# A change to a kernel

A Trainium2 kernel in raw Bass. Each change is traced through the code before it is run; then its result is given, and at the end why.

## The inputs

From the reference program:

~~~python
D_MODEL = 1024
BATCH = 1
SEQ = 256
DEPTH = 2
N_CONV_LAYERS = DEPTH // 2
N_MLA_LAYERS = DEPTH - N_CONV_LAYERS
CONV_WIDTH = 3
V_HEAD_DIM = 128
N_HEADS = D_MODEL // V_HEAD_DIM
QK_NOPE_DIM = 128
QK_ROPE_DIM = 64
KV_LORA_RANK = D_MODEL // 4
Q_LORA_RANK = 3 * D_MODEL // 8
D_FF = -(-8 * D_MODEL // (3 * 256)) * 256
ROPE_THETA = 10000.0
RMS_EPS = 1e-6
Q_BLOCK = 128
DEPTH_2 = 1
EPS = 1e-6
GRID_W = 64
D_MIX = D_MODEL
GLA_HEADS = 4
GLA_DK = 64
GLA_DV = 128
GLA_KEY_WIDTH = GLA_HEADS * GLA_DK
GLA_WIDTH = GLA_HEADS * GLA_DV
GLA_GATE_RANK = 16
GLA_GATE_NORM = 16.0
GLA_CHUNK = 64
ATT_HEADS = 8
ATT_KV_HEADS = 2
ATT_HEAD_DIM = 64
ATT_WIDTH = ATT_HEADS * ATT_HEAD_DIM
ATT_KV_WIDTH = ATT_KV_HEADS * ATT_HEAD_DIM
N_GROUPS = 8
EXPERTS_PER_GROUP = 8
N_EXPERTS = N_GROUPS * EXPERTS_PER_GROUP
TOP_K = 2
D_EXPERT = 512
MOE_BLOCK = 128
D_IN = 2336
_drawn_inputs = setup_inputs
def setup_inputs(seed=0):
    out = dict(first_inputs(seed))
    for name, value in second_inputs(seed + 1).items():
        if name != "x":
            out[name + "_2"] = value
    return out
def setup_inputs(seed=0):
    import zlib
    import numpy as np
    out = dict(_drawn_inputs(seed))
    spreads = {}
    factors = {'conv_ffn_norm_g': 3.571,
     'kv_norm_g': 6.471,
     'kv_latent_norm_g': 5.748,
     'mla_norm_g': 8.0,
     'mla_q_norm_g': 8.0,
     'mla_ffn_norm_g': 3.34,
     'gla_up_fwd_bias_2': 3.766,
     'gla_up_bwd_bias_2': 4.036,
     'gla_out_gain_2': 4.461,
     'q_norm_gain_2': 3.543,
     'k_norm_gain_2': 4.444,
     'att_out_gain_2': 4.831,
     'norm2_gain_2': 2.947,
     'b_group_2': 8.0,
     'b_expert_2': 7.219,
     'final_gain_2': 2.826}
    for name, (base, spread) in spreads.items():
        noise = np.random.default_rng([zlib.crc32(name.encode()), seed]).standard_normal(out[name].shape)
        drawn = base * np.exp(spread * noise) if base else spread * noise
        out[name] = __import__('jax').numpy.asarray(drawn.astype(out[name].dtype))
    for name, factor in factors.items():
        out[name] = (out[name] * factor).astype(out[name].dtype)
    return out
~~~

## The kernel

This version passes the check below. Parts that the changes do not touch are left out, as marked.

~~~python
import concourse.bass as bass
from concourse import mybir
import numpy as np
F32 = mybir.dt.float32
F32R = mybir.dt.float32r
I32 = mybir.dt.int32
U32 = mybir.dt.uint32
ALU = mybir.AluOpType
ACT = mybir.ActivationFunctionType
AX = mybir.AxisListType.X
P = 128
T = 256
TT = T // P
D = 1024
# ... lines 15 to 17 left out
JC = D // 256
JF = DFF // 256
HEADS = 8
NOPE = 128
ROPE = 64
VD = 128
QR = 384
KVR = 256
GH, DK, DV, CH = 4, 64, 128, 64
NCH = T // CH
AH, AKV, AD = 8, 2, 64
NG, EPG = 8, 8
NE = NG * EPG
# ... lines 31 to 74 left out
        at, n = CONST[name]
# ... lines 76 to 87 left out
    for tt in range(TT):
# ... lines 89 to 91 left out
        at = CONST["ax_cos"][0] + 32 * tt
        c[:, at:at + 32] = np.cos(ang)
        at = CONST["ax_sin"][0] + 32 * tt
# ... lines 95 to 99 left out
def program(nc, a, consts_d, out):
    sems, chained = {}, {}
    def s(name):
        name = chained.get(name, name)
        if name not in sems:
            sems[name] = nc.alloc_semaphore(name)
        return sems[name]
# ... lines 107 to 133 left out
    def mark(name, n):
        sem, base = stages.get(name, (name, 0))
        return s(sem), base + n
# ... lines 137 to 167 left out
    at = nc.lookup_mloc(x_slots).addr
# ... lines 169 to 171 left out
    work = sb("work", [P, WORK])
# ... lines 173 to 180 left out
    ps = nc.alloc_psum_tensor("ps", [P, 8, 512], F32)
# ... lines 182 to 184 left out
    def const(name):
        at, n = CONST[name]
        return cst[:, at:at + n]
    ident = const("ident")
    def col(name, i=0):
        return pcol[:, ROWS[name] + i:ROWS[name] + i + 1]
    def wk(at, n):
        assert at + n <= WORK
        return work[:, at:at + n]
    def bank(b, n=512, at=0):
        return ps[:, b, at:at + n]
    def num(u, i=None):
        return u if i is None else i * RAW + u
    def load(sp, u, unit, i=None):
# ... lines 199 to 202 left out
    def load_pair(sp, q, unit):
# ... lines 204 to 207 left out
        sp.dma_start(pair_part(q, 1)[1], unit[0]).then_inc(s(f"raw_full{(U_WOUT + q) % RAW}"), 16)
    def pair_hi(act, q):
        u = U_WOUT + q
        act.wait_ge(s(f"raw_full{u % RAW}"), 16 * (u // RAW + 1))
        act.activation(pair_part(q, 0)[0], pair_part(q, 1)[1], ACT.Copy).then_inc(s("hi_done"), 1)
# ... lines 213 to 216 left out
    def split_hi(act, u, n, i=None):
# ... lines 218 to 221 left out
        act.activation(w_split[:, u % SPLIT, 0, 0:n], raw[:, u % RAW, 0:n], ACT.Copy).then_inc(s("hi_done"), 1)
    def split_lo(dve, u, n, i=None):
        dve.wait_ge(s("hi_done"), num(u + 1, i))
        dve.tensor_tensor(w_split[:, u % SPLIT, 1, 0:n], raw[:, u % RAW, 0:n],
                          w_split[:, u % SPLIT, 0, 0:n].bitcast(F32), ALU.subtract).then_inc(s("raw_read"), 1)
    def lo_half(dve, u, half):
        n = size[u] // 2
        at = slice(n * half, n * half + n)
        dve.wait_ge(s("hi_done"), u + 1)
        return dve.tensor_tensor(w_split[:, u % SPLIT, 1, at], raw[:, u % RAW, at], w_split[:, u % SPLIT, 0, at].bitcast(F32), ALU.subtract)
# ... lines 232 to 247 left out
    def early_hi(act, u, part, parts):
        at = early_cols(part, parts)
        landed, done = (s(f"early{u}_{part}"), s("early_hi")) if part + 1 < parts else (s(f"raw_full{u}"), s("hi_done"))
        act.wait_ge(landed, 16)
        act.activation(w_split[:, u, 0, at], early_raw(u, part, parts), ACT.Copy).then_inc(done, 1)
    def early_lo(dve, u, part, parts):
        at = early_cols(part, parts)
# ... lines 255 to 260 left out
        dve.tensor_tensor(w_split[:, u, 1, at], early_raw(u, part, parts), w_split[:, u, 0, at].bitcast(F32), ALU.subtract)            .then_inc(done, 1)
# ... lines 262 to 273 left out
    def keep_busy(pe, n, b):
        for _ in range(n):
            pe.matmul(bank(b), zeros[:, :], zeros[:, None, :].broadcast_to([P, 4, P]), start=True, stop=True, skip_group_check=True)
# ... lines 277 to 301 left out
    def by_token(pe, u, outs, x, chunks, k, c, n, first, last_unit, cols=None, i=None, between=None, ready=None, tiles=range(TT)):
        unit_ready(pe, u, i)
        hi, lo = weights(u, k, c)
        for tt in tiles:
# ... lines 306 to 324 left out
        for g, (tt, part) in enumerate(HALVES):
# ... lines 326 to 334 left out
    def turn_left(pe, prev, tag):
        pe.wait_ge(*mark(f"{prev}_h", 2))
# ... lines 337 to 341 left out
    def turn_right(pe, prev, tt):
        pe.wait_ge(*mark(f"{prev}_h", 3 + tt))
# ... lines 344 to 360 left out
    def clear_acc(pe, prev=None):
        if prev is not None:
            pe.wait_ge(*mark(f"{prev}_h", 4))
        for tt in range(TT):
# ... lines 365 to 368 left out
    def packed(name, q):
        return a[name][bass.ds(q, 1)].rearrange("a p n -> p (a n)"), a[name].shape[2]
    def conv_unit(kind, j):
        return packed("conv_units", 4 * j + kind)
# ... lines 373 to 379 stand in the diff
    for j in range(JC):
        for q in range(4):
            size[4 * j + q] = UNIT
    for u in range(U_FFN1, U_MLA):
# ... lines 384 to 392 left out
    def ahead_hi(act, u):
        split_hi(act, u + SPLIT, size[u + SPLIT])
    def ahead_lo(dve, u):
        split_lo(dve, u + SPLIT, size[u + SPLIT])
    zeros = sb("zeros", [P, P], F32R)
    sel = sb("sel", [P, TT, P])
# ... lines 399 to 403 left out
    def dve_step(dve, ins):
        steps["dve"] += 1
        ins.then_inc(s("dve_steps"), 1)
        dve.wait_ge(s("dve_steps"), steps["dve"])
# ... lines 408 to 414 left out
    def turn_rows(pe, prev, tag, tt, ks):
        pe.wait_ge(*mark(f"{prev}_h", 1 if tt == 0 else 2 + ks[0] // 4))
# ... lines 417 to 420 left out
    def first_rows(pe, prev, tag):
        return lambda: turn_rows(pe, prev, tag, 0, range(KD))
    def sum_half(dve, prev, q, units_done):
        tt, part = HALVES[q]
        if q < 3:
            dve.wait_ge(*mark(f"{prev}_acc", q + 1))
        else:
            dve.wait_ge(s("used"), units_done)
        cs = slice(512 * part, 512 * part + 512)
# ... lines 430 to 437 stand in the diff
        operand_dve(dve, tag, NORM_BANKS, gain, dst, pairs=[1])
        lo_half(dve, split, 1).then_inc(s("raw_read"), 1)
        operand_dve(dve, tag, NORM_BANKS, gain, dst, pairs=[2, 3])
    def squares_act(act, prev, tag, tt):
        act.wait_ge(*mark(f"{prev}_h", 3 + tt))
        square(act, tag, tt, tt)
    def next_stage_act(act, prev, ssq_tag, tag, psum_tag, gain, dst):
        operand_act(act, tag, psum_tag, NORM_BANKS, gain, dst, pairs=[0, 1])
        squares_act(act, prev, ssq_tag, 0)
        operand_act(act, tag, psum_tag, NORM_BANKS, gain, dst, pairs=[2, 3])
        squares_act(act, prev, ssq_tag, 1)
    def both_rstd_dve(dve, tag):
        dve.wait_ge(*mark(f"{tag}_ssq", 2))
        dve.tensor_scalar(small[:, 2:4], small[:, 0:2], 1.0 / D, EPS, ALU.mult, ALU.add).then_inc(s("all_mean"), 1)
        dve.wait_ge(*mark(f"{tag}_rstd", 1))
    def both_rstd_pool(pool, tag, at=4):
        pool.wait_ge(*mark(f"{tag}_mean", 1))
        pool.tensor_tensor(small[:, at:at + 2], small[:, 2:4], const("half")[:, 0:1].broadcast_to([P, 2]), ALU.pow).then_inc(s("all_rstd"), 1)
# ... lines 456 to 458 left out
        for tt in range(TT):
# ... lines 460 to 463 left out
        for tt in range(TT):
# ... lines 465 to 503 left out
    def conv_pe(pe):
        for j in range(JC):
# ... lines 506 to 521 left out
            if j == 1:
                pe.wait_ge(s("rb"), rb_turns["cv"])
# ... lines 524 to 533 left out
    def conv_act(act):
# ... lines 535 to 544 left out
        for j in range(JC):
            u = conv_first_unit(j)
            def a_hi():
                act.wait_ge(s("cv_y"), 2 * j + 2)
                if j >= 2:
                    act.wait_ge(s("used"), conv_out_unit(j - 2) + 1)
                act.activation(aT_hi[:, j % 2].rearrange("p f t -> p (f t)"), wk(CV + 2048, 512), ACT.Copy)\
                    .then_inc(s("cv_ahi"), 1)
# ... lines 553 to 555 left out
            act.activation(wk(CV, 512), bank(conv_bank(j, 0)), ACT.Copy).then_inc(s("cv_c"), 1)
            ahead_hi(act, u)
            if j == 0:
                for tt in range(TT):
# ... lines 560 to 570 stand in the diff
                rope_tables_act(act)
    def conv_out_unit(j):
        return U_CONV + (4 * j + 6 if j < JC - 1 else N_CONV - 1)
    def conv_dve(dve):
        dve.wait_ge(s("pcol"), 16)
        for part in range(4):
            dve.wait_ge(*mark("cvx_hi", part + 1))
            for k in (2 * part, 2 * part + 1):
                last = dve.scalar_tensor_tensor(xT_lo[:, k, :], x_cols(k), col("conv_norm", k), xT_hi[:, k, :].bitcast(F32),
                                                ALU.mult, ALU.subtract)
# ... lines 581 to 586 left out
        for j in range(JC):
# ... lines 588 to 600 left out
            ahead_lo(dve, u)
# ... lines 602 to 606 left out
            if j == 0:
                both_rstd_dve(dve, "cv")
                dve.wait_ge(s("ident_loaded"), 16)
                rstd_rows_dve(dve, "cv", 4)
                ahead_lo(dve, u + 1)
# ... lines 612 to 617 stand in the diff
            each(lambda f: dve.scalar_tensor_tensor(t1[f], z[f][:, 1:T + 1], w[f][1], t0[f], ALU.mult, ALU.add))
            each(lambda f: dve.scalar_tensor_tensor(t0[f], z[f][:, 2:ZP], w[f][2], t1[f], ALU.mult, ALU.add))
            each(lambda f: dve.tensor_tensor(t0[f], t0[f], rb[:, :], ALU.mult))
            if j:
                ahead_lo(dve, u + 1)
# ... lines 623 to 626 left out
                dve.tensor_tensor(wk(CV + 2048 + f * T, T), bank(conv_bank(j, 2), T, f * T), t0[f], ALU.mult)\
                    .then_inc(s("cv_y"), 1)
            if j == ROWS_AT:
                gain = pcol[:, ROWS["norm1"]:ROWS["norm1"] + KD]
# ... lines 631 to 637 stand in the diff
                ahead_lo(dve, u + 3)
            if j == ROWS_AT:
                rope_tables_dve(dve)
    FG = 4096
    def ffn_pe(pe, n, base):
        t = f"ffn{n}"
        prev, after = (("cv", "mla"), ("mla", "n1"))[n - 1]
        def up(u, parity, i=None, ready=None):
            if ready is not None:
                by_channel_first(pe, u, 2 * parity, xT, prev, ready)
# ... lines 648 to 668 left out
    def ffn_act(act, n, base, prev, gain):
# ... lines 670 to 675 left out
        def a_hi(slot_j, jj, used, i=None):
            act.wait_ge(s(f"{t}_a"), jj)
            if used is not None:
                act.wait_ge(s("used"), num(used, i))
            act.activation(aT_hi[:, slot_j].rearrange("p f t -> p (f t)"), wk(FG + 512, 512), ACT.Copy)\
                .then_inc(s(f"{t}_ahi"), 1)
# ... lines 682 to 741 left out
    def rstd_pool(pool, tag, at, n):
        pool.wait_ge(*mark(f"{tag}_mean", 1))
        pool.tensor_tensor(small[:, at + n:at + 2 * n], small[:, at:at + n],
                           const("half")[:, 0:1].broadcast_to([P, n]), ALU.pow).then_inc(s("all_rstd"), 1)
    CL, CQ, KPE = 0, 512, 1280
# ... lines 747 to 756 left out
    def rope_tables_dve(dve):
# ... lines 758 to 762 left out
        for tt in range(TT):
# ... lines 764 to 774 left out
        dve.tensor_scalar(ang, ang, -1.0, float(np.pi / 2), ALU.mult, ALU.add).then_inc(s("angles"), 1)
# ... lines 776 to 790 left out
    def mla_pe(pe):
# ... lines 792 to 806 left out
        def latents(q, tiles=range(TT)):
            return by_token(pe, u + 2 + q, [[bank(6, 320)], [bank(7, 320)]], xT, range(4 * q, 4 * q + 4), 4, 320, 320,
                            q == 0, q == 1, ready="mlax_lo", tiles=tiles)
        latents(0).then_inc(s("used"), 1)
        latents(1, [0])
        pe.wait_ge(s("latents"), 1)
        for c in range(3):
            for tt in range(TT):
                last = pe.transpose(bank(2 + c // 2, P, (c % 2) * T + tt * P), wk(CQ + QR * tt + c * P, P), ident)
            if c:
                last.then_inc(s("lat_T"), 1)
        latents(1, [1]).then_inc(s("used"), 1)
        def plain_queries(unit, b, heads):
            unit_ready(pe, unit)
# ... lines 821 to 826 stand in the diff
        def rotary_queries(unit, b):
            unit_ready(pe, unit)
            hi, lo = weights(unit, 3, ROPE * HEADS)
            for tt in range(TT):
# ... lines 831 to 836 stand in the diff
            hi, lo = weights(unit, 2, 1024)
            for hh in range(4):
                for k in range(2):
                    cs = slice(256 * hh, 256 * hh + NOPE)
# ... lines 841 to 855 stand in the diff
                for tt in range(TT):
                    last = pe.transpose(bank(4 + half, P, c * T + tt * P), wk(QPE + 512 * tt + 256 * half + c * P, P), ident)
            last.then_inc(s("qpe_T"), 1)
        def scores(pair):
# ... lines 860 to 877 left out
        def head(t):
            if t % 2 and t + 1 < HEADS:
                scores((t + 1) // 2)
            if 1 <= t <= HEADS:
                v = t - 1
                pe.wait_ge(s("probs"), v + 1)
                if v:
                    pe.wait_ge(s("pt_read"), v)
                for q in range(3):
                    last = pe.transpose(bank(2, P, q * P), wk(PB + 384 * (v % 2) + q * P, P), ident)
                last.then_inc(s("probs_T"), 1)
            if t >= 2:
                v = t - 2
                pe.wait_ge(s("pt_read"), v + 1)
                if v:
                    pe.wait_ge(s("at_lo"), v)
                o = T * (v % 2)
                pt = wk(PT + 384 * (v % 2), 384)
                pe.matmul(bank(3, T, o), wk(VV + VD * v, VD), pt[:, 0:T], start=True, stop=False, skip_group_check=True)
                pe.matmul(bank(3, P, o + P), wk(VV + 1024 + VD * v, VD), pt[:, T:384], start=False, stop=True, skip_group_check=True)\
                    .then_inc(s("att"), 1)
        def out_unit(q, tiles=range(TT)):
            pe.wait_ge(s("at_lo"), 2 * q + 2)
            if q == 3:
                return by_token_last(pe, u + 13, xT, [6, 7], "mla", "ffn2")
# ... lines 903 to 925 stand in the diff
        scores(0)
        plain_queries(u + 8, 4, 2).then_inc(s("used"), 1)
        head(1)
        pe.wait_ge(s("qn_read"), 3)
# ... lines 930 to 938 stand in the diff
                    pe.wait_ge(s("v_read"), 2)
                head(4 + 2 * q + tt)
                out_unit(q, [tt])
        out_unit(3)
    def mla_act(act):
        u = U_MLA
        next_stage_act(act, "ffn1", "mla", "mlaq", "mla_T", lambda k: col("mla_norm", k), xS)
        ahead_hi(act, u - 1)
        operand_act(act, "mlax", "mla_T", NORM_BANKS, lambda k: col("kv_norm", k), xT, also="mlaq_lo")
        def latent_squares(units, b, n, at):
            act.wait_ge(s("used"), units)
# ... lines 950 to 962 left out
        def queries_read(done, first, heads, b):
            act.wait_ge(*done)
            act.activation(wk(QN + T * first, T * heads), ps[:, b:b + heads // 2, :].rearrange("p b n -> p (b n)"), ACT.Copy).then_inc(s("qn_read"), 1)
        def keys_read(q, b):
            act.wait_ge(s("keys"), q + 1)
            act.activation(wk(KN + 1024 * q, 1024), ps[:, b:b + 2, :].rearrange("p b n -> p (b n)"), ACT.Copy).then_inc(s("kn_read"), 1)
        def rotated_read(half):
            act.wait_ge(s("qpe_T"), half + 1)
            act.activation(wk(QPT + 512 * half, 512), bank(4 + half), ACT.Copy).then_inc(s("qpt"), 1)
        def head(t):
            if t < HEADS:
                m = 32 + 8 * (t % 2)
                act.wait_ge(s("smax"), t + 1)
                if t >= 2:
                    act.wait_ge(s("probs_T"), t - 1)
                for tt, (c0, n) in enumerate(((0, P), (P, T))):
                    last = act.activation(wk(PB + 384 * (t % 2) + c0, n), wk(SM + 384 * (t % 2) + c0, n), ACT.Exp,
                                          bias=small[:, m + 2 + tt:m + 3 + tt], scale=SCALE, accum_out=small[:, m + 4 + tt:m + 5 + tt])
                last.then_inc(s("exps"), 1)
            if 1 <= t <= HEADS:
                v = t - 1
                act.wait_ge(s("probs_T"), v + 1)
                if v >= 2:
                    act.wait_ge(s("att"), v - 1)
                act.activation(wk(PT + 384 * (v % 2), 384), bank(2, 384), ACT.Copy).then_inc(s("pt_read"), 1)
            if t >= 2:
                v = t - 2
                act.wait_ge(s("att"), v + 1)
                act.activation(xT_hi[:, v, :], bank(3, T, T * (v % 2)), ACT.Copy).then_inc(s("at_hi"), 1)
        ahead_hi(act, u + 4)
        queries_read((s("used"), u + 5), 0, 4, 0)
# ... lines 994 to 1003 stand in the diff
        queries_read((s("used"), u + 9), 6, 2, 4)
        ahead_hi(act, u + 7)
        head(1)
        keys_read(1, 4)
        head(2)
        ahead_hi(act, u + 8)
        head(3)
        ahead_hi(act, u + 9)
        for t in range(4, 8):
            head(t)
        ahead_hi(act, u + 10)
# ... lines 1015 to 1018 left out
    def mla_dve(dve):
# ... lines 1020 to 1023 left out
        dve.tensor_scalar(small[:, 2:4], small[:, 0:2], 1.0 / D, EPS, ALU.mult, ALU.add).then_inc(s("all_mean"), 1)
# ... lines 1025 to 1029 left out
        for tt in range(TT):
            last = dve.tensor_scalar(wk(CQ + QR * tt, QR), bank(4 + tt, QR), small[:, 14 + tt:15 + tt], small[:, 4 + tt:5 + tt],
                                     ALU.mult, ALU.mult)
        last.then_inc(s("latents"), 1)
# ... lines 1034 to 1038 left out
        for tt in range(TT):
# ... lines 1040 to 1044 left out
        for tt in range(TT):
# ... lines 1046 to 1048 left out
        last.then_inc(s("latents"), 1)
# ... lines 1050 to 1054 left out
        def values_read(unit, q):
            dve.wait_ge(s("used"), unit + 1)
            dve.tensor_copy(wk(VV, 2048).rearrange("p (t n) -> p t n", t=2)[:, :, 512 * q:512 * q + 512], ps[:, 6:8, :])\
                .then_inc(s("v_read"), 1)
        def maxima(t):
            m = 32 + 8 * (t % 2)
            sm = wk(SM + 384 * (t % 2), 384)
            dve.wait_ge(s("scores"), t // 2 + 1)
            if t >= 2:
                dve.wait_ge(s("exps"), t - 1)
            dve.tensor_tensor(sm, bank(t % 2, 384), const("causal"), ALU.add).then_inc(s("sc_read"), 1)
            dve.wait_ge(s("sc_read"), t + 1)
            dve.tensor_reduce(small[:, m:m + 1], sm[:, 0:P], AX, ALU.max)
            dve_step(dve, dve.tensor_reduce(small[:, m + 1:m + 2], sm[:, P:384], AX, ALU.max))
            dve.tensor_scalar(small[:, m + 2:m + 4], small[:, m:m + 2], -SCALE, None, ALU.mult).then_inc(s("smax"), 1)
        def head(t):
            if t % 2 == 0 and t + 1 < HEADS:
                maxima(t + 1)
            if t < HEADS:
                m = 32 + 8 * (t % 2)
                dve.wait_ge(s("exps"), t + 1)
                dve_step(dve, dve.reciprocal(small[:, m + 6:m + 8], small[:, m + 4:m + 6]))
# ... lines 1077 to 1104 stand in the diff
        for t in range(5, 8):
            head(t)
        ahead_lo(dve, u + 10)
        head(8)
        head(9)
        ahead_lo(dve, u + 11)
    GROW = 9216
    SCALES = 26
    def end1_dve(dve):
# ... lines 1114 to 1116 left out
        dve.tensor_scalar(small[:, 2:4], small[:, 0:2], 1.0 / D, EPS, ALU.mult, ALU.add).then_inc(s("all_mean"), 1)
        ahead_lo(dve, U_WIN - 1)
        for tt in range(TT):
# ... lines 1120 to 1124 left out
        dve.tensor_scalar(small[:, 22:24], small[:, 20:22], 1.0 / D, EPS, ALU.mult, ALU.add).then_inc(s("all_mean"), 1)
        for tt in range(TT):
# ... lines 1127 to 1134 left out
        for tt in range(TT):
            act.wait_ge(s("gained"), tt + 1)
            act.activation(wk(D * tt, D), h[:, tt, :], ACT.Square, accum_out=small[:, 6 + tt:7 + tt]).then_inc(s("all_ssq"), 1)
    def end1_pool(pool):
        both_rstd_pool(pool, "end1")
        pool.wait_ge(*mark("n1_mean", 1))
        pool.tensor_tensor(small[:, 24:26], small[:, 22:24], const("half")[:, 0:1].broadcast_to([P, 2]), ALU.pow).then_inc(s("all_rstd"), 1)
    GQ, GK, GV, SG, ZT, QK, AV = 2048, 2560, 3072, 4096, 5120, 5632, 6912
    A = [0, 1024] + [7168 + 1024 * q for q in range(7)]
    LOGIT = 7168
    OG, OSUM = A[3], A[4]
    def blk(q, *dims):
        return wk(A[q], 1024)
    def dpt(q):
        return wk(A[q], 1024).rearrange("p (d r t) -> p d r t", d=2, r=2)
    def chunks(q, d):
        return wk(A[q] + 512 * d, 512).rearrange("p (g c) -> p g c", c=CH)
# ... lines 1152 to 1154 left out
    def win_pe(pe):
# ... lines 1156 to 1168 left out
        def halves(unit, b, q):
            outs = [[bank(b + tt)] for tt in range(TT)]
            by_token(pe, u + unit, outs, xT, range(4 * q, 4 * q + 4), 4, 512, 512, q == 0, q == 1).then_inc(s("used"), 1)
# ... lines 1172 to 1199 left out
        last.then_inc(s("aqT"), 1)
        pe.wait_ge(*mark("gqk_read", 1))
        for tt in range(TT):
            last = pe.transpose(bank(2, P, P * tt), wk(QK + 640 * tt + 512, P), ident)
        last.then_inc(s("akT"), 1)
# ... lines 1205 to 1246 left out
        for tt in range(TT):
# ... lines 1248 to 1267 left out
        for tt in range(TT):
# ... lines 1269 to 1275 left out
    def win_act(act):
# ... lines 1277 to 1281 left out
        for tt in range(TT):
# ... lines 1283 to 1295 left out
        ahead_hi(act, u + 4)
        act.wait_ge(*mark("absx", 1))
        act_step(act, act.activation(blk(5), blk(3), ACT.Exp, scale=-1.0))
        act.activation(blk(3), blk(5), ACT.Ln, bias=1.0).then_inc(s("softplus"), 1)
        ahead_hi(act, u + 5)
        ahead_hi(act, u + 6)
        act.wait_ge(s("used"), u + 8)
# ... lines 1303 to 1319 stand in the diff
        last.then_inc(s("gv_read"), 1)
        gqa_act(act)
        pair_hi(act, 3)
    def qk_squares_dve(dve):
        parts = [(A[5], 0, 1024), (A[6], 1024, 256)]
        dve.wait_ge(*mark("qk_read", 1))
# ... lines 1326 to 1331 stand in the diff
                                     wk(at, n).rearrange("p (g c) -> p g c", c=AD), AX, ALU.add)
        dve_step(dve, last)
        dve.tensor_scalar(small[:, 170:190], small[:, 88:108], 1.0 / AD, EPS, ALU.mult, ALU.add).then_inc(s("all_mean"), 1)
    RTAB = 13568
# ... lines 1336 to 1347 left out
    def qk_rope_pool(pool):
        def step(n, ins):
            ins.then_inc(s("pool_steps"), 1)
            pool.wait_ge(s("pool_steps"), n)
# ... lines 1352 to 1356 left out
        for tt in range(TT):
            for q in range(4):
                for kind, g, n in kinds:
                    last = pool.tensor_tensor(t[tt][q][:, g:g + n, :], x[tt][:, g:g + n, :, q % 2],
                                             rope_tab(kind, tt, q)[:, None, :].broadcast_to([P, n, 32]), ALU.mult)
        step(1, last)
        for tt in range(TT):
            pool.tensor_tensor(x[tt][:, :, :, 0], t[tt][0], t[tt][1], ALU.subtract)
            last = pool.tensor_tensor(x[tt][:, :, :, 1], t[tt][2], t[tt][3], ALU.add)
        step(2, last)
    def qk_scaled_pool(pool):
        pool.wait_ge(*mark("qkn_rstd", 1))
        groups = wk(QK, 1280).rearrange("p (g c) -> p g c", c=AD)
        pool.tensor_tensor(groups, groups, small[:, 190:210][:, :, None].broadcast_to([P, 20, AD]), ALU.mult).then_inc(s("qk"), 1)
# ... lines 1371 to 1409 stand in the diff
        for d in range(2):
            dve.tensor_tensor(wk(A[0] + 512 * d, 512), wk(GQ, 512), wk(A[4] + 512 * d, 512), ALU.mult)
        dve.wait_ge(*mark("e", 2))
        for d in range(2):
            last = dve.tensor_tensor(wk(A[1] + 512 * d, 512), wk(GK, 512), wk(A[6] + 512 * d, 512), ALU.mult)
        last.then_inc(s("qe_ke"), 1)
        dve.wait_ge(*mark("e", 3))
        for d in range(2):
            last = dve.tensor_tensor(wk(A[8] + 512 * d, 512), wk(GK, 512), wk(A[7] + 512 * d, 512), ALU.mult)
# ... lines 1419 to 1426 left out
    def mask_room_pool(pool):
# ... lines 1428 to 1430 left out
        pool.memset(blk(7), 0.0).then_inc(s("mask_room"), 1)
# ... lines 1432 to 1444 left out
    def gla_states_dve(dve):
# ... lines 1446 to 1449 left out
        for q in range(3):
            for d in range(2):
                n = q + 1 if d == 0 else 2 - q
                m = n - 1 if d == 0 else n + 1
                for r in range(2):
# ... lines 1455 to 1457 left out
                    else:
                        prev = wk(A[(5, 8)[d]] + 256 * (m - 1 if d == 0 else m) + DV * r, DV)
# ... lines 1460 to 1467 left out
        for tt in range(TT):
# ... lines 1469 to 1473 left out
    QT, KT, PB2, PT2, OA, ON = 0, ZT, 1024, 2048, 3072, 0
    def xw(at, n):
        return x_slots[:, at:at + n]
    def slot(hd):
        return hd % 4, hd // 4
    P_BANK, O_BANK, OG_BANK, ON_BANK = 2, 3, 4, 0
    def gqa_pe(pe):
# ... lines 1481 to 1514 left out
        def turned_on():
            pe.wait_ge(s("on"), 1)
            for c in range(4):
                for tt in range(TT):
                    last = pe.transpose(bank(ON_BANK + c // 2, P, (c % 2) * T + P * tt), xw(ON + 512 * tt + P * c, P), ident)
                if c % 2:
                    last.then_inc(s("on_T"), 1)
        pe.wait_ge(s("akt"), 1)
        scores(0)
# ... lines 1524 to 1530 stand in the diff
                scores(t + 1)
            if t == 2:
                gla_kv_pe(pe)
            turned(t - 1)
# ... lines 1535 to 1558 left out
    def gla_rstd_pool(pool):
        for tt in range(TT):
            pool.wait_ge(*mark("g_mean", tt + 1))
            pool.tensor_tensor(small[:, 80 + 4 * tt:84 + 4 * tt], small[:, 72 + 4 * tt:76 + 4 * tt],
                               const("half")[:, 0:1].broadcast_to([P, 4]), ALU.pow).then_inc(s("all_rstd"), 1)
    def gqa_act(act):
        for t in range(AH + 1):
# ... lines 1566 to 1575 left out
            if t == 4:
                act.wait_ge(*mark("past", 1))
                act.activation(blk(0), ps[:, 6:8, :].rearrange("p b n -> p (b n)"), ACT.Copy).then_inc(s("past_read"), 1)
            if t >= 1:
# ... lines 1580 to 1583 left out
                act.activation(xw(PT2 + 512 * (v % 2), 512), bank(P_BANK), ACT.Copy).then_inc(s("apt_read"), 1)
            if t >= 7:
                pair_hi(act, t - 6)
            if t == 1:
                act.wait_ge(*mark("kl_T", 1))
                act.activation(blk(6), ps[:, 4:6, :].rearrange("p b n -> p (b n)"), ACT.Copy).then_inc(s("klt"), 1)
# ... lines 1590 to 1598 left out
        for tt in range(TT):
# ... lines 1600 to 1647 left out
        for tt in range(TT):
# ... lines 1649 to 1653 left out
    ONE = 7584
# ... lines 1655 to 1667 left out
    def first_gather(pe, tt):
        pe.wait_ge(s(("sel_first", "sel")[tt]), 1)
# ... lines 1670 to 1675 left out
    def router_pe(pe):
# ... lines 1677 to 1694 left out
        pe.matmul(bank(RANK_BANK[0], NE), const("before"), a0, start=True, stop=True, skip_group_check=True).then_inc(s("ranks"), 1)
# ... lines 1696 to 1700 left out
        pe.matmul(bank(RANK_BANK[1], NE), const("before"), a1, start=False, stop=True, skip_group_check=True).then_inc(s("ranks"), 1)
# ... lines 1702 to 1707 left out
    def router_act(act):
# ... lines 1709 to 1726 left out
        for tt in range(TT):
# ... lines 1728 to 1731 left out
        for tt in range(TT):
            m = 40 * tt
            act.wait_ge(s("vdiff"), tt + 1)
            act.activation(small[:, m + 31:m + 32], small[:, m + 30:m + 31], ACT.Exp).then_inc(s("vexp"), 1)
    def router_dve(dve):
        def add_part(q):
# ... lines 1738 to 1743 left out
            dve.tensor_tensor(h[:, tt, at:at + n], h[:, tt, at:at + n], src, ALU.add).then_inc(s("all_h"), 1)
# ... lines 1745 to 1761 left out
        iota = const("iota")
        def choose(tt):
# ... lines 1764 to 1783 left out
            ones = wk(ONE + 2 * NE * tt, 2 * NE).rearrange("p (c n) -> p c n", c=2)
            dve_step(dve, dve.tensor_tensor(ones, iota[:, None, 0:NE].broadcast_to([P, 2, NE]), at(28, 2)[:, :, None].broadcast_to([P, 2, NE]),
                                            ALU.is_equal))
            dve.tensor_tensor(wk(AA + NE * tt, NE), ones[:, 0, :], ones[:, 1, :], ALU.add).then_inc(s("choices"), 1)
        def gates(tt):
# ... lines 1789 to 1791 left out
            dve.tensor_tensor(at(30), at(17), at(16), ALU.subtract).then_inc(s("vdiff"), 1)
        def first_select(tt):
# ... lines 1794 to 1800 left out
            dve.tensor_scalar(sel[:, tt, :], sel[:, tt, :], tiny[:, N2 + tt:N2 + tt + 1], None, ALU.mult)\
                .then_inc(s(("sel_first", "sel")[tt]), 1)
# ... lines 1803 to 1807 left out
    def by_tile(at, n=1):
# ... lines 1809 to 1817 left out
        for tt in range(TT):
            last = dve.tensor_scalar(wk(GATE + NE * tt, NE), wk(ONE + 128 * tt, NE), by_tile(36)[:, tt, :], None, ALU.mult)
        dve_step(dve, last)
        for tt in range(TT):
# ... lines 1822 to 1879 left out
        at = RAW + 2 * ((U_WOUT + 1 + k - 6) % SPLIT)
# ... lines 1881 to 1883 left out
        at = (wk(XT2, D), wk(XT2 + D, D), frow[:, :], late_consts[:, :])[k]
# ... lines 1885 to 1956 left out
    def moe_pe(pe):
# ... lines 1958 to 1983 left out
        def gather(quad, half, b):
            if half == 0:
                pe.wait_ge(s("sel"), quad + 1)
# ... lines 1987 to 2082 left out
    def moe_act(act):
        act.activation(tiny[:, 2:3], cst[:, 0:1], ACT.Silu)
        act.sem_inc(s("y_out"), 1)
        def gu_out(at, d, par):
            act.wait_ge(s("moe_read"), doubles_before(at, d + 2))
            act.activation(wk(GU, BLK), bank(par, BLK), ACT.Copy).then_inc(s("gu_read"), 1)
# ... lines 2089 to 2093 left out
        def y_out(at, d, par, b):
            act.wait_ge(s("moe_read"), doubles_before(at, d + 1))
            act.activation(wk(YS + BLK * par, BLK), bank(b, BLK), ACT.Copy).then_inc(s("y_out"), 1)
# ... lines 2097 to 2123 left out
        def last_out(done):
            act.wait_ge(s("moe_read"), done * DOUBLES)
            act.activation(wk(YS + BLK, BLK), bank(0, BLK), ACT.Copy).then_inc(s("y_out"), 1)
# ... lines 2127 to 2133 left out
    def moe_dve(dve):
        gain2 = pcol[:, ROWS["norm2"] + 4:ROWS["norm2"] + 8]
        def column(at, e, tt, n=1):
# ... lines 2137 to 2139 left out
        def select(e, quad):
# ... lines 2141 to 2148 left out
            last.then_inc(s("sel"), 1)
# ... lines 2150 to 2155 left out
        def x_half(quad, b):
            dve.wait_ge(s("x_second"), quad + 1)
            dve.tensor_tensor(xstat[:, 4:8, :], bank(b).rearrange("p (k m) -> p k m", k=4),
                              gain2[:, :, None].broadcast_to([P, 4, P]), ALU.mult).then_inc(s("xd"), 1)
# ... lines 2160 to 2174 left out
        def one_round(r):
# ... lines 2176 to 2195 left out
            dve.tensor_scalar(wk(RANK, 2 * NE), wk(RANK, 2 * NE), -float(CAP), None, ALU.add).then_inc(s("next_ranks"), 1)
# ... lines 2197 to 2204 left out
    def end_act(act, n):
        act.wait_ge(s("combined"), n + 1)
        for tt in range(TT):
# ... lines 2208 to 2213 left out
        act.activation(h[:, 1, HALF:D], h[:, 1, HALF:D], ACT.Copy, scale=small[:, 7:8]).then_inc(s("result_act"), 1)
        act.wait_ge(s("result_act"), 1)
        act.dma_start(out[0, P:T, HALF:D], h[:, 1, HALF:D]).then_inc(s("stored"), 16)
    def end_pool(pool):
        for tt in range(TT):
            pool.wait_ge(*mark("end_mean", tt + 1))
            pool.tensor_tensor(small[:, 6 + tt:7 + tt], small[:, 4 + tt:5 + tt], const("half")[:, 0:1], ALU.pow).then_inc(s("all_rstd"), 1)
    def end_dve(dve, n):
        def gained(part):
            dve.tensor_tensor(part_of(h[:, 1, :], part), part_sums(1, part), part_of(frow[:, :], part), ALU.mult).then_inc(s("gained_out"), 1)
        def mean(tt):
            dve.wait_ge(*mark("end_ssq", 2 * tt + 2))
            dve.scalar_tensor_tensor(small[:, 4 + tt:5 + tt], small[:, tt:tt + 1], EPS, small[:, 2 + tt:3 + tt], ALU.add, ALU.add)                .then_inc(s("all_mean"), 1)
# ... lines 2227 to 2243 left out
    with nc.Block() as block:
# ... lines 2245 to 2283 left out
        def _(pool):
# ... lines 2285 to 2293 left out
            for at, n, src in ((0, AD, "q_norm_gain_2"), (AD, AD, "k_norm_gain_2"), (2 * AD, NG, "b_group_2"),
                               (2 * AD + NG, NE, "b_expert_2")):
                pool.dma_start(rowp[:, at:at + n], a[src].broadcast_to([P, n])).then_inc(s("rowp"), 16)
# ... lines 2297 to 2302 left out
            pool.dma_start(wk(GROW, D), a["final_norm_g"][None, :].broadcast_to([P, D])).then_inc(s("grow"), 16)
# ... lines 2304 to 2356 left out
    return np.stack(units, axis=1).reshape(-1, P, units[0].shape[2])
def packed_weights(v):
# ... lines 2359 to 2374 left out
    plain, turned = heads[:, :, 0:NOPE].reshape(QR, HEADS * NOPE), heads[:, :, NOPE:].reshape(QR, HEADS * ROPE)
# ... lines 2376 to 2408 left out
def kernel(**inputs):
# ... lines 2410 to 2414 left out
    units = packed_weights(given)
# ... lines 2416 to 2425 left out
~~~

## The check

Each version is built for the chip and then run in the instruction-level simulator with its race detector on. The run must end, and the outputs must be finite and agree with the reference within bounds. A version can fail by a data race, a semaphore race, a deadlock, NaN or inf, wrong values, a read of memory that it has not written, or a refusal by the build. The simulator fills memory that was never written with NaN and refuses most reads of bytes that still belong to an earlier tile.

## Change 1, to the kernel above

~~~diff
--- before.py
+++ after.py
@@ -373,7 +373,7 @@
     def ffn_unit(n, kind, j):
         return packed(f"ffn{n}_units", j * 3 + kind)
     mla_units = [packed(name, q) for name, qs in (("dq_units", range(2)), ("dkv_units", range(2)), ("uq_first_units", [0]), ("uq_rope_units", [0]),
-                                                  ("ukv_units", [0]), ("uq_last_units", range(2)), ("ukv_units", [1]), ("wo_units", range(4))) for q in qs]
+                                                  ("uq_last_units", [0]), ("ukv_units", [0]), ("uq_last_units", [1]), ("ukv_units", [1]), ("wo_units", range(4))) for q in qs]
     win_units = [packed("win_units", q) for q in range(3)] + [packed("win_gate_units", 0)] + [packed("win_units", q) for q in range(3, 9)]
     wout_units = [packed("wout_units", q) for q in range(4)]
     size = [0] * U_MOE
@@ -430,8 +430,11 @@
         dve.tensor_tensor(h[:, tt, cs], h[:, tt, cs], ACC[tt][part], ALU.add).then_inc(s("all_h"), 1)
     def next_stage_dve(dve, units_done, prev, split, tag, gain, dst):
         sum_half(dve, prev, 0, units_done)
-        lo_half(dve, split, 0)
+        if prev != "cv":
+            lo_half(dve, split, 0)
         sum_half(dve, prev, 1, units_done)
+        if prev == "cv":
+            lo_half(dve, split, 0)
         sum_half(dve, prev, 2, units_done)
         operand_dve(dve, tag, NORM_BANKS, gain, dst, pairs=[0])
         sum_half(dve, prev, 3, units_done)
@@ -560,11 +563,8 @@
                     act.wait_ge(s(f"h_loaded{tt}"), 16)
                     square(act, "cv", tt, tt)
             ahead_hi(act, u + 1)
-            if j == JC - 1:
-                a_hi()
             ahead_hi(act, u + 2)
-            if j < JC - 1:
-                a_hi()
+            a_hi()
             if j:
                 ahead_hi(act, u + 3)
             if j == ROWS_AT:
@@ -612,6 +612,7 @@
                 rstd_rows_out(dve, "cv", 4)
                 dve.wait_ge(s("rb"), rb_turns["cv"])
                 dve_step(dve, dve.tensor_tensor(wk(RB_SQ, T), rb[:, :], rb[:, :], ALU.mult))
+                ahead_lo(dve, u + 2)
             dve.wait_ge(s("cv_z"), j + 1)
             each(lambda f: dve.tensor_tensor(z[f][:, 2:ZP], z[f][:, 2:ZP], wk(RB_SQ, T), ALU.mult))
             each(lambda f: dve.tensor_scalar(t0[f], z[f][:, 0:T], w[f][0], None, ALU.mult))
@@ -631,7 +632,8 @@
                 dve.tensor_tensor(gain, gain, pcol[:, ROWS["final_norm"]:ROWS["final_norm"] + KD], ALU.mult).then_inc(s("norm1_gain"), 1)
             if j == JC - 1:
                 a_lo()
-            ahead_lo(dve, u + 2)
+            if j:
+                ahead_lo(dve, u + 2)
             if j < JC - 1:
                 a_lo()
             if 0 < j < JC - 1:
@@ -821,6 +823,8 @@
             hi, lo = weights(unit, 3, NOPE * heads)
             for hh in range(heads):
                 for k in range(3):
+                    if unit == u + 4 and hh == 0 and k % 2 == 0:
+                        pe.wait_ge(*mark("cq_lo", k // 2 + 1))
                     cs = slice(NOPE * hh, NOPE * hh + NOPE)
                     last = passes(pe, bank(b + hh // 2, T, (hh % 2) * T), hi[:, k, cs], lo[:, k, cs], xS_hi[:, k, :], xS_lo[:, k, :], k == 0, k == 2)
             return last
@@ -831,6 +835,8 @@
                 for k in range(3):
                     ts = slice(tt * P, tt * P + P)
                     last = passes(pe, bank(b + tt), xS_hi[:, k, ts], xS_lo[:, k, ts], hi[:, k, :], lo[:, k, :], k == 0, k == 2)
+                if tt == 0:
+                    key_latents()
             last.then_inc(s("used"), 1)
         def keys(unit, b):
             unit_ready(pe, unit)
@@ -841,15 +847,16 @@
                     last = passes(pe, bank(b + hh // 2, T, (hh % 2) * T), hi[:, k, cs], lo[:, k, cs], xT_hi[:, 6 + k, :], xT_lo[:, 6 + k, :],
                                   k == 0, k == 1)
             last.then_inc(s("keys"), 1)
-        def values(unit, units):
+        def values(unit, units, tiles=range(TT)):
             hi, lo = weights(unit, 2, 1024)
-            for tt in range(TT):
+            for tt in tiles:
                 for k in range(2):
                     ts = slice(tt * P, tt * P + P)
                     m = [w[:, k, :].rearrange("p (h c) -> p h c", c=256)[:, :, NOPE:256] for w in (hi, lo)]
                     last = passes(pe, bank(6 + tt).rearrange("p (h c) -> p h c", c=VD), xT_hi[:, 6 + k, ts], xT_lo[:, 6 + k, ts],
                                   m[0], m[1], k == 0, k == 1)
-            last.then_inc(s("used"), units)
+            if tiles[-1] == TT - 1:
+                last.then_inc(s("used"), units)
         def rotated(half):
             pe.wait_ge(s("qpe"), 1)
             for c in range(2):
@@ -903,23 +910,23 @@
             last = by_token(pe, u + 10 + q, ACC, xT, [2 * q, 2 * q + 1], 2, D, 512, q == 0, False, tiles=tiles)
             if tiles[-1] == TT - 1:
                 last.then_inc(s("used"), 1)
-        pe.wait_ge(*mark("cq_lo", 2))
+        def key_latents():
+            pe.wait_ge(s("latents"), 2)
+            for c in range(2):
+                for tt in range(TT):
+                    last = pe.transpose(bank(2, P, c * T + tt * P), wk(CL + 256 * tt + c * P, P), ident)
+            last.then_inc(s("lat_T"), 1)
+            for tt in range(TT):
+                last = pe.transpose(bank(3, P, tt * P), wk(KPE + P * tt, P), ident)
+            last.then_inc(s("lat_T"), 1)
         plain_queries(u + 4, 0, 4).then_inc(s("used"), 1)
         rotary_queries(u + 5, 4)
-        pe.wait_ge(s("latents"), 2)
-        for c in range(2):
-            for tt in range(TT):
-                last = pe.transpose(bank(2, P, c * T + tt * P), wk(CL + 256 * tt + c * P, P), ident)
-        last.then_inc(s("lat_T"), 1)
-        for tt in range(TT):
-            last = pe.transpose(bank(3, P, tt * P), wk(KPE + P * tt, P), ident)
-        last.then_inc(s("lat_T"), 1)
-        plain_queries(u + 7, 6, 2).then_inc(s("plain"), 1)
+        plain_queries(u + 6, 6, 2).then_inc(s("used"), 1)
         pe.wait_ge(*mark("cl_lo", 1))
         pe.wait_ge(s("kpt"), 1)
-        keys(u + 6, 2)
+        keys(u + 7, 2)
         pe.wait_ge(s("qn_read"), 2)
-        values(u + 6, 2)
+        values(u + 7, 1)
         for half in range(2):
             rotated(half)
         pe.wait_ge(s("kn_read"), 1)
@@ -930,9 +937,10 @@
         keys(u + 9, 4)
         head(2)
         pe.wait_ge(s("v_read"), 1)
-        values(u + 9, 1)
+        values(u + 9, 1, [0])
         pe.wait_ge(s("kn_read"), 2)
         head(3)
+        values(u + 9, 1, [1])
         for q in range(3):
             for tt in range(TT):
                 if q == 1 and tt == 0:
@@ -994,10 +1002,10 @@
         operand_act(act, "cl", "lat_T", [(2, 2)], lambda k: col("kv_latent", k), xT, first=6, at=2)
         act.wait_ge(s("lat_T"), 4)
         act.activation(wk(KPT, T), bank(3, T), ACT.Copy).then_inc(s("kpt"), 1)
-        queries_read((s("plain"), 1), 4, 2, 6)
+        queries_read((s("used"), u + 7), 4, 2, 6)
         ahead_hi(act, u + 5)
+        ahead_hi(act, u + 6)
         keys_read(0, 2)
-        ahead_hi(act, u + 6)
         for half in range(2):
             rotated_read(half)
         head(0)
@@ -1077,28 +1085,30 @@
                 pb = wk(PB + 384 * (t % 2), 384)
                 dve.tensor_scalar(pb[:, 0:P], pb[:, 0:P], small[:, m + 6:m + 7], None, ALU.mult)
                 dve.tensor_scalar(pb[:, P:384], pb[:, P:384], small[:, m + 7:m + 8], None, ALU.mult).then_inc(s("probs"), 1)
-            if t % 2 and t + 1 < HEADS:
+            if t % 2 and t + 1 < HEADS and t != 3:
                 maxima(t + 1)
             if t >= 2:
                 v = t - 2
                 dve.wait_ge(s("at_hi"), v + 1)
                 dve.tensor_tensor(xT_lo[:, v, :], bank(3, T, T * (v % 2)), xT_hi[:, v, :].bitcast(F32), ALU.subtract)\
                     .then_inc(s("at_lo"), 1)
+            if t == 3:
+                maxima(t + 1)
         ahead_lo(dve, u + 3)
         ahead_lo(dve, u + 4)
         operand_dve(dve, "cl", [(2, 2)], lambda k: col("kv_latent", k), xT, first=6)
         dve.wait_ge(s("used"), u + 6)
         rotate(4)
         ahead_lo(dve, u + 5)
+        ahead_lo(dve, u + 6)
         values_read(u + 7, 0)
-        ahead_lo(dve, u + 6)
         maxima(0)
         head(0)
         head(1)
         ahead_lo(dve, u + 7)
         head(2)
+        head(3)
         values_read(u + 9, 1)
-        head(3)
         ahead_lo(dve, u + 8)
         head(4)
         ahead_lo(dve, u + 9)
@@ -1303,17 +1313,17 @@
         for tt in range(TT):
             last = act.activation(wk(SG + 512 * tt, 512), bank(6 + tt), ACT.Silu, scale=row_scale(tt))
         last.then_inc(s("sg_read"), 1)
-        pair_hi(act, 0)
-        act.wait_ge(*mark("aqT", 1))
-        act.activation(xw(QT, 1024), ps[:, 0:2, :].rearrange("p b n -> p (b n)"), ACT.Copy)
-        act.wait_ge(*mark("akT", 1))
-        act.activation(wk(KT, T), bank(2, T), ACT.Copy).then_inc(s("akt"), 1)
         act.wait_ge(*mark("d1d3", 1))
         act.activation(blk(4), blk(2), ACT.Exp).then_inc(s("e"), 1)
         act.activation(blk(6), blk(2), ACT.Exp, scale=-1.0).then_inc(s("e"), 1)
         act.activation(blk(7), blk(3), ACT.Exp).then_inc(s("e"), 1)
         act.wait_ge(*mark("e", 3))
         act.activation(blk(2), blk(5), ACT.Exp).then_inc(s("e"), 1)
+        pair_hi(act, 0)
+        act.wait_ge(*mark("aqT", 1))
+        act.activation(xw(QT, 1024), ps[:, 0:2, :].rearrange("p b n -> p (b n)"), ACT.Copy)
+        act.wait_ge(*mark("akT", 1))
+        act.activation(wk(KT, T), bank(2, T), ACT.Copy).then_inc(s("akt"), 1)
         act.wait_ge(s("used"), u + 10)
         for tt in range(TT):
             last = act.activation(wk(GV + 512 * tt, 512), bank(4 + tt), ACT.Copy, scale=row_scale(tt))
@@ -1326,6 +1336,8 @@
         for at, first, n in parts:
             last = dve.tensor_tensor(wk(at, n), wk(QK + first, n), wk(QK + first, n), ALU.mult)
         last.then_inc(s("qk_squared"), 1)
+        return parts
+    def qk_means_dve(dve, parts):
         dve.wait_ge(s("qk_squared"), 1)
         for at, first, n in parts:
             last = dve.tensor_reduce(small[:, 88 + first // AD:88 + (first + n) // AD],
@@ -1371,39 +1383,39 @@
     def win_dve(dve):
         u = U_WIN
         ahead_lo(dve, u)
+        ahead_lo(dve, u + 1)
         rstd_rows_out(dve, "n1", 0)
-        ahead_lo(dve, u + 1)
-        qk_squares_dve(dve)
+        within = sel[:, :, :].rearrange("p t n -> p (t n)")
+        dve.tensor_scalar(within.rearrange("p (g c) -> p g c", c=CH), const("iota")[:, None, :].broadcast_to([P, TT * P // CH, CH]),
+                          1.0, None, ALU.min)
         dve.wait_ge(s("rb"), rb_turns["n1"])
         dve.wait_ge(s("used"), u + 4)
         dve.tensor_tensor(wk(ZT, T), bank(Z_BANK, T), rb[:, :], ALU.mult).then_inc(s("zt"), 1)
+        parts = qk_squares_dve(dve)
         ahead_lo(dve, u + 2)
         ahead_lo(dve, u + 3)
+        qk_means_dve(dve, parts)
         dve.wait_ge(*mark("gate_read", 1))
+        dve.scalar_tensor_tensor(blk(3), blk(2), -1.0, blk(2), ALU.mult, ALU.max).then_inc(s("absx"), 1)
         dve.tensor_scalar(blk(4), blk(2), 0.0, 1.0 / 16, ALU.min, ALU.mult)
-        dve_step(dve, dve.tensor_scalar(blk(3), blk(2), -1.0, None, ALU.mult))
-        dve.tensor_tensor(blk(3), blk(3), blk(2), ALU.max).then_inc(s("absx"), 1)
         ahead_lo(dve, u + 4)
         dve.wait_ge(s("used"), u + 6)
         dve.tensor_tensor(wk(GQ, 1024).rearrange("p (q t) -> p q t", q=4), ps[:, 2:4, :].rearrange("p b (q t) -> p (b q) t", q=2),
                           rb2(4), ALU.mult).then_inc(s("gqk_read"), 1)
         dve.wait_ge(*mark("softplus", 1))
         dve_step(dve, dve.scalar_tensor_tensor(blk(2), blk(3), -1.0 / 16, blk(4), ALU.mult, ALU.add))
-        for g in range(2 * NCH):
-            dve.tensor_tensor_scan(chunks(5, 0)[:, g, :], const("ones")[:, 0:CH], chunks(2, 0)[:, g, :], 0.0, ALU.mult, ALU.add)
-            last = dve.tensor_tensor_scan(chunks(4, 1)[:, g, :], const("ones")[:, 0:CH], chunks(2, 1)[:, g, :], 0.0, ALU.mult, ALU.add)
+        for at in (512, 768, 0, 256):
+            last = dve.tensor_tensor_scan(wk(A[4 if at >= 512 else 5] + at, TT * P), within, wk(A[2] + at, TT * P), 0.0, ALU.mult, ALU.add)
         dve_step(dve, last)
+        dve_step(dve, dve.tensor_tensor(chunks(5, 1), chunks(2, 1), chunks(4, 1), ALU.subtract))
         ahead_lo(dve, u + 5)
-        for g in range(2 * NCH):
-            last = dve.scalar_tensor_tensor(chunks(5, 1)[:, g, :], chunks(2, 1)[:, g, :], chunks(4, 1)[:, g, CH - 1:CH],
-                                            chunks(4, 1)[:, g, :], ALU.add, ALU.subtract)
-        dve_step(dve, last)
-        ahead_lo(dve, u + 6)
+        dve_step(dve, dve.tensor_tensor(chunks(5, 1), chunks(5, 1), chunks(4, 1)[:, :, CH - 1:CH].broadcast_to([P, 2 * NCH, CH]), ALU.add))
         for d in range(2):
             b = chunks(5, d)
             dve.tensor_tensor(chunks(2, d), b, b[:, :, REF[d]:REF[d] + 1].broadcast_to([P, 2 * NCH, CH]), ALU.subtract)
             last = dve.tensor_tensor(chunks(3, d), b[:, :, LAST[d]:LAST[d] + 1].broadcast_to([P, 2 * NCH, CH]), b, ALU.subtract)
         last.then_inc(s("d1d3"), 1)
+        ahead_lo(dve, u + 6)
         dve.wait_ge(*mark("gqk_read", 1))
         dve_step(dve, dve.tensor_scalar(wk(GQ, 512), wk(GQ, 512), DK ** -0.5, None, ALU.mult))
         dve.wait_ge(*mark("e", 1))
@@ -1524,7 +1536,6 @@
         scores(1)
         gla_scores_pe(pe)
         gla_keys_pe(pe)
-        keep_busy(pe, 2, P_BANK)
         for t in range(1, AH + 1):
             pe.wait_ge(s("aexps"), t)
             if t + 1 < AH:
~~~

### Trace

1. Hunks in order.
 - `mla_units`: the first `uq_last_units` moves to slot u+6, `ukv_units` 0 to u+7.
 - `next_stage_dve`: for "cv", `lo_half` runs after `sum_half` 1.
 - `conv_act`, `conv_dve`: `a_hi` comes after `ahead_hi(u + 2)`; `ahead_lo(u + 2)` runs early when j is 0.
 - `mla_pe`: the `cq_lo` wait goes inside `plain_queries`; `key_latents` goes between the rotary tiles; `values(u+9)` is split by tile; "plain" becomes "used".
 - `mla_act`, `mla_dve`: reordered to match; `maxima(4)` moves to the end of `head(3)`.
 - `win_act`: the four Exps (semaphore "e", blocks 4, 6, 7, 2) precede `pair_hi(act, 0)` and the `aqT`/`akT` waits.
 - `qk_squares_dve` is split in two.
 - `win_dve`: a 0/1 mask in `sel`, four long scans, a fused absolute value, a changed order of blocks 3 and 4, and `ahead_lo(u + 6)` moved.
 - `gqa_pe`: `keep_busy` removed.

2. "used" counts in MLA. Unit u+4 gives 1 (total u+5), rotary gives u+6, `plain_queries(u + 6, 6, 2)` gives u+7, `values(u + 7, 1)` gives u+8, unit u+8 gives u+9, `values(u + 9, 1, [1])` gives u+10. Readers: `queries_read((s("used"), u + 7)...)`, `values_read(u + 7, 0)` waits u+8, `queries_read((s("used"), u + 9), 6...)`, `values_read(u + 9, 1)` waits u+10. All of them match. Unit sizes sit in lines left out.

3. Does `plain_queries(u + 4)` read xS too early? k=0 waits `cq_lo` 1 and k=2 waits `cq_lo` 2. Pair 0 holds columns 0 and 1, pair 1 holds 2, so the waits cover their readers. `key_latents` rewrites banks 2 and 3, which held the `cq` transposes; its PE position after `cq_lo` 2 protects them.

4. Can the heads deadlock? DVE `head(3)` needs `at_hi` 2, from `att` 2, issued in PE `head(3)`, ahead of `values(u + 9, 1, [1])`. `maxima(4)` needs `scores(2)`, issued at the start of PE `head(3)`. DVE then reaches `values_read(u + 9, 1)`, and PE `out_unit(0)` finds `at_lo` 2 given. No cycle appears.

5. Conv. In the last trip DVE's `a_lo` precedes `ahead_lo(u + 2)`, while ACT now does `ahead_hi(u + 2)` first. ACT's `a_hi` waits `cv_y`, incremented by DVE before both, so ACT can proceed. At j = 0 `ahead_lo(u + 2)` waits for a hi that ACT issues before `a_hi`, hence without waiting for `cv_y`. The moved `lo_half` is only a reorder on one engine.

6. The mask: `min(iota, 1)` gives 0,1,1,... per 64 columns, since iota is compared with expert numbers from 0. `within` has 256 columns; a scan of `within*state + x` restarts at each chunk. Offsets 512 and 768 write A[4], 0 and 256 write A[5], the same places as the old loops. The width of `const("iota")` is in left-out lines; 64 is needed for the broadcast, and the use `0:NE` is compatible with that. The suffix sum `chunks(2,1) - chunks(4,1) + last` equals the old expression, with a `dve_step` after each part.

7. Absolute value: `(blk2 * -1) max blk2` equals the old pair, and ACT's Exp waits `absx`, incremented by that instruction.

8. Is the write of block 4 still ordered before its read? Before, `dve.tensor_scalar(blk(4), ...)` stood ahead of a `dve_step` on block 3, whose wait covered it. Now it comes after the `absx` increment and carries no increment. The read is `dve.scalar_tensor_tensor(blk(2), blk(3), -1.0 / 16, blk(4), ...)`. Between them DVE waits on `hi_done`, `used` u+6 and `softplus`.

9. Could one of those waits follow the block 4 write indirectly? `softplus` follows ACT's Exp and Ln, released by `absx`, from before the write. `used` u+6 is PE finishing unit u+5, and `hi_done` is ACT splitting a weight unit; neither shown chain needs a DVE increment later than block 4. The only DVE increments after the write are `raw_read` of `ahead_lo(u + 4)` and `gqk_read`, and DVE does not wait on `gqk_read` until after the block 2 computation. The VectorE page of the Trainium skill states that the pipeline drain does not make a same-engine read after write safe, though one intervening DVE operation removed the staleness in its measurement. The kernel itself synchronises such pairs even at a distance: `dve.wait_ge(*mark("gqk_read", 1))` guards a later DVE read of GQ. So this pair is left unordered by any semaphore.

10. The moved Exps dropped a second ordering. Formerly "e" came after ACT's `aqT` wait; `aqT` follows the transposes of QK, which Pool scales after its rotation. DVE writes `wk(A[8] + 512 * d, 512)` after `e` 3, with A[8] = 7168 + 6*1024 = 13312, so columns 13312 to 14335. `RTAB = 13568` lies inside this range, and `qk_rope_pool` reads `rope_tab`. If that table is in `work` at RTAB, as the name indicates (the lines are left out), nothing printed now orders Pool's read before DVE's write. Pool's temporaries `t` have an unprinted place too.

11. The rest: `ahead_lo(u + 6)` after `d1d3` only delays a weight split. `qk_means_dve` keeps its `qk_squared` wait. Removing `keep_busy` takes away writes of zeros to P_BANK only. After the mask, `sel` is not filled again until the router's `first_select`, later on DVE.

12. Weighing: units, heads, scans and conv hold. The block 4 read after write loses its covering wait on every schedule, and the A[8]/rope-table overlap is a possible second fault of the same kind. Arithmetic would still come out right, so the forecast is that the race detector stops the run with a data race on block 4. The remaining doubt is whether intervening DVE instructions satisfy the detector.

Verdict before the run: it fails with a data race (chance of passing: 21 in 100).

### Result

The version failed with a data race.

~~~text
RaceCondition: Single-core race (core 0)
READ(work) without proper synchronization with prior op WRITE(work) which is DVE instruction #477, but this READ is only synchronized with DVE instructions through #476.
Prior Instruction I-2492 : DVE TensorScalarPtr out=[dt.float32@work_set+9216:[[14336, 128], [1, 1024]]] in=[dt.float32@work_set+7168:[[14336, 128], [1, 1024]], 0, 0.0625] op0=AluOpType.min reverse0=False op1=AluOpType.mult reverse1=False apply_transpose=False is_tensor_scalar_addr=False is_scalar_tensor_tensor=False is_tensor_tensor_scan=False negate_second_output=False 
Current Instruction I-2498 : DVE TensorScalarPtr wait:S[win_act]>=3 out=[dt.float32@work_set+7168:[[14336, 128], [1, 1024]]] in=[dt.float32@work_set+8192:[[14336, 128], [1, 1024]], -0.0625, dt.float32@work_set+9216:[[14336, 128], [1, 1024]]] op0=AluOpType.mult reverse0=False op1=AluOpType.add reverse1=False apply_transpose=False is_tensor_scalar_addr=False is_scalar_tensor_tensor=True is_tensor_tensor_scan=False negate_second_output=False  update:S[dve_steps]++1
~~~

## Trying a fix

Step 8 found it: DVE #477 is the block 4 write (9216), the current read is the `blk(2)` sum, and #476 is `absx`, reached through `softplus`. The write needs a counted wait. Step 10's likely table overlap gets the `aqT` wait restored on DVE.

~~~diff
--- before.py
+++ after.py
@@ -1398,5 +1398,5 @@
         dve.wait_ge(*mark("gate_read", 1))
         dve.scalar_tensor_tensor(blk(3), blk(2), -1.0, blk(2), ALU.mult, ALU.max).then_inc(s("absx"), 1)
-        dve.tensor_scalar(blk(4), blk(2), 0.0, 1.0 / 16, ALU.min, ALU.mult)
+        dve_step(dve, dve.tensor_scalar(blk(4), blk(2), 0.0, 1.0 / 16, ALU.min, ALU.mult))
         ahead_lo(dve, u + 4)
         dve.wait_ge(s("used"), u + 6)
@@ -1419,4 +1419,5 @@
         dve.wait_ge(*mark("gqk_read", 1))
         dve_step(dve, dve.tensor_scalar(wk(GQ, 512), wk(GQ, 512), DK ** -0.5, None, ALU.mult))
+        dve.wait_ge(*mark("aqT", 1))
         dve.wait_ge(*mark("e", 1))
         for d in range(2):
~~~

`dve_step` counts the block 4 write and waits for it before the later read, while `absx` still goes first. The `aqT` wait on DVE restores an order that formerly ran through ACT ahead of "e", so it should add no cycle. The remaining risk is a fault hidden behind the first: the Exps now write blocks 6 and 7 earlier, and Pool's temporaries have an unprinted place. A pass is more likely than not. Chance of passing: 72 in 100.

The patched version failed with a data race.

~~~text
RaceCondition: Single-core race (core 0)
WRITE(work) without proper synchronization with prior op READ(work) which is Pool instruction #56, but this WRITE is only synchronized with Pool instructions through #39.
Prior Instruction I-678 :  PL TensorTensor wait:S[pool_steps]>=1 out=[dt.float32@work_set+5632:[[14336, 128], [2, 320]]] in=[dt.float32@work_set+12288:[[14336, 128], [1, 320]], dt.float32@work_set+12608:[[14336, 128], [1, 320]]] op=AluOpType.subtract 
Current Instruction I-1250 : ACT Activation out=[dt.float32@work_set+12288:[[14336, 128], [1, 1024]]] in=[dt.float32@work_set+8192:[[14336, 128], [1, 1024]], 0, 1, 0] func=ActivationFunctionType.Exp  update:S[win_act]++1
~~~

### A second try, on top of the first

The first fault is gone: the block 4 read no longer shows, and a second fault that it hid appears. Pool #56 reads rotation products at 12288 and 12608 and writes QK at 5632; this is the first subtraction after `step(1, last)` in `qk_rope_pool`. ACT's `act.activation(blk(7), blk(3), ACT.Exp)` reads 8192 and writes 12288, because A[7] = 7168 + 5 * 1024. ACT is ordered only after Pool #39. The change moved the Exps ahead of ACT's `aqT` wait, which had followed Pool's scaled QK through PE's transposes; the DVE wait of the first try cannot hold ACT. The repair is an `aqT` wait just before block 7. Blocks 4 and 6 stay early, since their writes come first on ACT and were not reported.

~~~diff
--- before.py
+++ after.py
@@ -1317,4 +1317,5 @@
         act.activation(blk(4), blk(2), ACT.Exp).then_inc(s("e"), 1)
         act.activation(blk(6), blk(2), ACT.Exp, scale=-1.0).then_inc(s("e"), 1)
+        act.wait_ge(*mark("aqT", 1))
         act.activation(blk(7), blk(3), ACT.Exp).then_inc(s("e"), 1)
         act.wait_ge(*mark("e", 3))
~~~

`aqT` follows PE's reads of the QK that Pool scales after its rotation, so Pool's product reads come before the block 7 write. Before the change ACT waited for `aqT` ahead of every Exp, so the wait needs nothing from "e" and should close no cycle. No count changes. DVE's own `aqT` wait covers likely temporaries in blocks 0, 1 and 8. The remaining risk is a further fault later in the run, behind this stop. Chance of passing: 80 in 100.

The patched version passed the check.

The run confirms that both reported races are gone; the patched version was not run on a chip. It cures them but over-orders. ACT now holds the Exps into blocks 7 and 2 for PE's transposes, where the end of Pool's rotation alone would do for the reported race. The DVE `aqT` wait guesses at left-out lines, and no run tested it alone. That `aqT` comes after Pool's rotation rests on left-out lines too, but there the passing run bears it out. ACT's later `aqT` wait is now redundant. "Ahead of every Exp" is false: `act.activation(blk(5), blk(3), ACT.Exp, scale=-1.0)` already stood before that wait.

## Why change 1 failed

A read after write on VectorE needs a completed increment that a later wait proves, or an explicit drain, not program order; the message shows it, and the VectorE page of the Trainium skill agrees that the pipeline drain does not make such a pair safe. Before the change, the `dve_step` on `blk(3)` protected block 4.

The second fault has the cross-engine form of the rule: before an engine writes over scratch, a wait must prove that the other engine's reads of it have ended. ACT's `aqT` wait ahead of the "e" Exps used to prove that for block 7, through PE's transposes of the QK that Pool had scaled.

On a chip (not run) harm from the block 4 pair is unlikely: the subtract of `ahead_lo(u + 4)` and the GQ multiply stand between, and that page measured one intervening DVE operation removing the staleness. That is a measurement, not a guarantee. No such cover exists between Pool and ACT: without a wait, the Exp could overwrite products that Pool had yet to read.

The trace in hindsight. Steps 8 and 9 decided the first fault, and its message settles step 12's doubt: intervening DVE instructions do not satisfy this checker.

Step 10 found the cause of the second, the `aqT` order lost with the moved Exps, but followed it to another write. It named DVE's A[8] write and the likely table at `RTAB`; the race reported was ACT's write of block 7 over Pool's temporaries, whose place step 10 left as unprinted. No run reported the A[8] overlap. In the patched version the `aqT` wait before the third "e" orders that write after Pool's rotation too. Step 6 also rested on unprinted contents of `iota`.

To carry over. When a fused or reordered DVE sequence drops a `dve_step`, list the earlier writes that its wait covered, and check that each is still covered, before its read, by an explicit drain or by an increment, its own or a later DVE compute instruction's, that a wait proves. A round trip through ACT proves only the DVE work up to the latest DVE increment that ACT had waited for, directly or through another engine, when it sent its own: here `absx`. When work moves ahead of a wait, list also what other engines still read or write in the memory that it writes, and what they still write in the memory that it reads.
